# Opening the expert accumulators on PSUM banks whose written-bits earlier matmuls and transposes leave set, with the matching ACT and semaphore order

A Trainium2 kernel in raw Bass, reviewed for correctness before it was run.

## The reference

~~~python
import math
import jax, jax.numpy as jnp
from jax import lax
import numpy as np
D_MODEL = 1024
BATCH = 1
SEQ = 256
DEPTH = 2
CHUNK = 64
Q_BLOCK = 128
EPS = 1e-6
A_HEADS = 4
A_DK = 64
A_DV = 2 * A_DK
B_HEADS = 4
B_DH = 64
IDX_HEADS = 8
IDX_DIM = 32
DSA_TOPK_MAX = 256
C_HEADS = 4
C_Q_LORA = 256
C_KV_LORA = 128
C_NOPE = 32
C_ROPE = 16
C_DV = 64
ROPE_THETA = 10000.0
REL_BUCKETS = 32
REL_MAX_DIST = 128
N_GROUPS = 4
EXPERTS_PER_GROUP = 8
N_EXPERTS = N_GROUPS * EXPERTS_PER_GROUP
TOP_K_IN_GROUP = 2
D_EXPERT = 512
MOE_BLOCK = 256
IN_SPLITS = (A_HEADS * 2 * A_DK, A_HEADS * 2 * A_DK, A_HEADS * A_DV,
             B_HEADS * B_DH, B_HEADS * B_DH, B_HEADS * B_DH,
             IDX_HEADS * IDX_DIM, IDX_DIM, IDX_HEADS,
             C_Q_LORA, C_KV_LORA, C_ROPE)
D_IN = sum(IN_SPLITS)
D_MIX = A_HEADS * A_DV + B_HEADS * B_DH + C_HEADS * C_DV
kernel_name = "hymba_style_diff_dsa_mla_hiermoe"
def _rms_norm(x, g):
    xf = x.astype(jnp.float32)
    y = xf * lax.rsqrt(jnp.mean(xf * xf, axis=-1, keepdims=True) + EPS)
    return (y * g.astype(jnp.float32)).astype(x.dtype)
def _t5_bucket(rel):
    half = REL_BUCKETS // 2
    exact = half // 2
    ret = jnp.where(rel > 0, half, 0)
    n = jnp.abs(rel)
    nf = jnp.maximum(n, 1).astype(jnp.float32)
    large = exact + (jnp.log(nf / exact) / math.log(REL_MAX_DIST / exact) * (half - exact)).astype(jnp.int32)
    large = jnp.minimum(large, half - 1)
    return ret + jnp.where(n < exact, n, large)
def _chunk_mask(q0, n_keys):
    t = q0 + jnp.arange(Q_BLOCK)
    s = jnp.arange(n_keys)
    return (s[None, :] // CHUNK) <= (t[:, None] // CHUNK)
def _rel_bias(table, q0, n_keys):
    t = q0 + jnp.arange(Q_BLOCK)
    s = jnp.arange(n_keys)
    b = table[_t5_bucket(s[None, :] - t[:, None])]
    return jnp.transpose(b, (2, 0, 1)).astype(jnp.float32)
def _rope_tables(seq):
    pos = jnp.arange(seq, dtype=jnp.float32)
    inv = ROPE_THETA ** (-jnp.arange(0, C_ROPE, 2, dtype=jnp.float32) / C_ROPE)
    ang = pos[:, None] * inv[None, :]
    return jnp.cos(ang), jnp.sin(ang)
def _rope(x, cos, sin):
    xf = x.astype(jnp.float32)
    x1, x2 = jnp.split(xf, 2, axis=-1)
    return jnp.concatenate([x1 * cos - x2 * sin, x1 * sin + x2 * cos], axis=-1).astype(x.dtype)
def _diff_attention(q, k, v, lam, lam_init, sub_gain, table):
    seq = q.shape[1]
    outs = []
    for q0 in range(0, seq, Q_BLOCK):
        n_keys = q0 + Q_BLOCK
        logits = jnp.einsum('bqhmd,bkhmd->bhmqk', q[:, q0:n_keys], k[:, :n_keys],
                            preferred_element_type=jnp.float32) * (A_DK ** -0.5)
        logits = logits + _rel_bias(table, q0, n_keys)[None, :, None]
        logits = jnp.where(_chunk_mask(q0, n_keys), logits, -jnp.inf)
        p = jax.nn.softmax(logits, axis=-1)
        a = p[:, :, 0] - lam * p[:, :, 1]
        outs.append(jnp.einsum('bhqk,bkhd->bqhd', a.astype(v.dtype), v[:, :n_keys]))
    o = jnp.concatenate(outs, axis=1)
    return _rms_norm(o, sub_gain) * (1.0 - lam_init)
def _dsa_attention(q, k, v, q_idx, k_idx, w_idx, table):
    seq = q.shape[1]
    topk = min(DSA_TOPK_MAX, seq // 4)
    outs = []
    for q0 in range(0, seq, Q_BLOCK):
        q1 = q0 + Q_BLOCK
        n_idx = max(q1, topk)
        t = q0 + jnp.arange(Q_BLOCK)
        s = jnp.arange(n_idx)
        adm = (s[None, :] // CHUNK) <= (t[:, None] // CHUNK)
        dots = jnp.einsum('bqhd,bkd->bqhk', q_idx[:, q0:q1], k_idx[:, :n_idx],
                          preferred_element_type=jnp.float32) * (IDX_DIM ** -0.5)
        w = w_idx[:, q0:q1].astype(jnp.float32) * (IDX_HEADS ** -0.5)
        score = jnp.einsum('bqh,bqhk->bqk', w, jax.nn.relu(dots))
        score = jnp.where(adm[None], score, -jnp.inf)
        vals, sel = lax.top_k(score, topk)
        valid = jnp.isfinite(vals)
        k_sel = jax.vmap(lambda kk, ii: kk[ii])(k, sel)
        v_sel = jax.vmap(lambda vv, ii: vv[ii])(v, sel)
        bias = table[_t5_bucket(sel - t[None, :, None])].astype(jnp.float32)
        logits = jnp.einsum('bqhd,bqkhd->bqhk', q[:, q0:q1], k_sel,
                            preferred_element_type=jnp.float32) * (B_DH ** -0.5)
        logits = logits + jnp.swapaxes(bias, 2, 3)
        logits = jnp.where(valid[:, :, None, :], logits, -jnp.inf)
        p = jax.nn.softmax(logits, axis=-1)
        outs.append(jnp.einsum('bqhk,bqkhd->bqhd', p.astype(v.dtype), v_sel))
    return jnp.concatenate(outs, axis=1)
def _mla(c_q, c_kv, k_r, q_gain, kv_gain, w_uq, w_ukv, cos, sin):
    bsz, seq, _ = c_q.shape
    q = (_rms_norm(c_q, q_gain) @ w_uq).reshape(bsz, seq, C_HEADS, C_NOPE + C_ROPE)
    q_nope = q[..., :C_NOPE]
    q_rope = _rope(q[..., C_NOPE:], cos[:, None], sin[:, None])
    kv = (_rms_norm(c_kv, kv_gain) @ w_ukv).reshape(bsz, seq, C_HEADS, C_NOPE + C_DV)
    k_nope, v = kv[..., :C_NOPE], kv[..., C_NOPE:]
    k_rope = _rope(k_r, cos, sin)
    scale = (C_NOPE + C_ROPE) ** -0.5
    outs = []
    for q0 in range(0, seq, Q_BLOCK):
        n_keys = q0 + Q_BLOCK
        logits = (jnp.einsum('bqhd,bkhd->bhqk', q_nope[:, q0:n_keys], k_nope[:, :n_keys],
                             preferred_element_type=jnp.float32)
                  + jnp.einsum('bqhr,bkr->bhqk', q_rope[:, q0:n_keys], k_rope[:, :n_keys],
                               preferred_element_type=jnp.float32)) * scale
        logits = jnp.where(_chunk_mask(q0, n_keys), logits, -jnp.inf)
        p = jax.nn.softmax(logits, axis=-1)
        outs.append(jnp.einsum('bhqk,bkhd->bqhd', p.astype(v.dtype), v[:, :n_keys]))
    return jnp.concatenate(outs, axis=1)
def _hier_moe(x, w_group, b_group, w_expert, b_expert, w_gate, w_up, w_down):
    bsz, seq, d = x.shape
    n = bsz * seq
    xf = x.reshape(n, d)
    xr = xf.astype(jnp.float32)
    g_prob = jax.nn.softmax(xr @ w_group.astype(jnp.float32) + b_group.astype(jnp.float32), axis=-1)
    g_p, g_sel = lax.top_k(g_prob, 1)
    e_logits = (xr @ w_expert.astype(jnp.float32) + b_expert.astype(jnp.float32))
    e_logits = e_logits.reshape(n, N_GROUPS, EXPERTS_PER_GROUP)
    e_logits = jnp.take_along_axis(e_logits, g_sel[:, :, None], axis=1)[:, 0]
    e_p, e_sel = lax.top_k(jax.nn.softmax(e_logits, axis=-1), TOP_K_IN_GROUP)
    gate = g_p * e_p / jnp.sum(e_p, axis=-1, keepdims=True)
    expert = g_sel * EXPERTS_PER_GROUP + e_sel
    n_assign = n * TOP_K_IN_GROUP
    flat_e = expert.reshape(-1)
    flat_tok = jnp.repeat(jnp.arange(n), TOP_K_IN_GROUP)
    flat_gate = gate.reshape(-1)
    order = jnp.argsort(flat_e)
    se, stok, sgate = flat_e[order], flat_tok[order], flat_gate[order]
    counts = jnp.bincount(flat_e, length=N_EXPERTS)
    padded = (counts + MOE_BLOCK - 1) // MOE_BLOCK * MOE_BLOCK
    pad_end = jnp.cumsum(padded)
    pad_start = pad_end - padded
    raw_start = jnp.cumsum(counts) - counts
    dest = pad_start[se] + (jnp.arange(n_assign) - raw_start[se])
    n_rows = (n_assign + MOE_BLOCK - 1) // MOE_BLOCK * MOE_BLOCK + N_EXPERTS * MOE_BLOCK
    n_blocks = n_rows // MOE_BLOCK
    buf = jnp.zeros((n_rows, d), x.dtype).at[dest].set(xf[stok])
    blk_e = jnp.minimum(jnp.searchsorted(pad_end, jnp.arange(n_blocks) * MOE_BLOCK, side='right'),
                        N_EXPERTS - 1)
    def expert_block(args):
        xb, e = args
        h = jax.nn.silu(xb @ w_gate[e]) * (xb @ w_up[e])
        return h @ w_down[e]
    y = lax.map(expert_block, (buf.reshape(n_blocks, MOE_BLOCK, d), blk_e)).reshape(n_rows, d)
    y = y[dest] * sgate[:, None].astype(y.dtype)
    out = jax.ops.segment_sum(y, stok, num_segments=n)
    return out.reshape(bsz, seq, d)
def setup_inputs(seed: int = 0) -> dict:
    key = jax.random.key(seed)
    ks = jax.random.split(key, 24)
    f32 = jnp.float32
    def nrm(k, shape, scale):
        return jax.random.normal(k, shape, f32) * scale
    def gain(k, shape):
        return 1.0 + 0.02 * jax.random.normal(k, shape, f32)
    return {
        "x": nrm(ks[0], (BATCH, SEQ, D_MODEL), 1.0),
        "w_in": nrm(ks[1], (DEPTH, D_MODEL, D_IN), D_MODEL ** -0.5),
        "w_out": nrm(ks[2], (DEPTH, D_MIX, D_MODEL), D_MIX ** -0.5),
        "norm_mix": gain(ks[3], (DEPTH, D_MODEL)),
        "norm_ffn": gain(ks[4], (DEPTH, D_MODEL)),
        "rel_bias": nrm(ks[5], (REL_BUCKETS, A_HEADS + B_HEADS), 0.5),
        "lam_q1": nrm(ks[6], (DEPTH, A_DK), 0.1),
        "lam_k1": nrm(ks[7], (DEPTH, A_DK), 0.1),
        "lam_q2": nrm(ks[8], (DEPTH, A_DK), 0.1),
        "lam_k2": nrm(ks[9], (DEPTH, A_DK), 0.1),
        "diff_subln": gain(ks[10], (DEPTH, A_DV)),
        "mla_q_norm": gain(ks[11], (DEPTH, C_Q_LORA)),
        "mla_kv_norm": gain(ks[12], (DEPTH, C_KV_LORA)),
        "w_uq": nrm(ks[13], (DEPTH, C_Q_LORA, C_HEADS * (C_NOPE + C_ROPE)), C_Q_LORA ** -0.5),
        "w_ukv": nrm(ks[14], (DEPTH, C_KV_LORA, C_HEADS * (C_NOPE + C_DV)), C_KV_LORA ** -0.5),
        "w_group": nrm(ks[15], (DEPTH, D_MODEL, N_GROUPS), D_MODEL ** -0.5),
        "b_group": nrm(ks[16], (DEPTH, N_GROUPS), 0.01),
        "w_expert": nrm(ks[17], (DEPTH, D_MODEL, N_EXPERTS), D_MODEL ** -0.5),
        "b_expert": nrm(ks[18], (DEPTH, N_EXPERTS), 0.01),
        "w_gate": nrm(ks[19], (DEPTH, N_EXPERTS, D_MODEL, D_EXPERT), D_MODEL ** -0.5),
        "w_up": nrm(ks[20], (DEPTH, N_EXPERTS, D_MODEL, D_EXPERT), D_MODEL ** -0.5),
        "w_down": nrm(ks[21], (DEPTH, N_EXPERTS, D_EXPERT, D_MODEL), D_EXPERT ** -0.5),
        "norm_final": gain(ks[22], (D_MODEL,)),
    }
def reference(x, w_in, w_out, norm_mix, norm_ffn, rel_bias, lam_q1, lam_k1, lam_q2, lam_k2,
              diff_subln, mla_q_norm, mla_kv_norm, w_uq, w_ukv, w_group, b_group, w_expert,
              b_expert, w_gate, w_up, w_down, norm_final):
    bsz, seq, _ = x.shape
    cos, sin = _rope_tables(seq)
    split_at = np.cumsum(IN_SPLITS)[:-1].tolist()
    table_a = rel_bias[:, :A_HEADS]
    table_b = rel_bias[:, A_HEADS:]
    for l in range(DEPTH):
        h = _rms_norm(x, norm_mix[l])
        z = h @ w_in[l]
        (aq, ak, av, bq, bk, bv, iq, ik, iw, cq, ckv, ckr) = jnp.split(z, split_at, axis=-1)
        lam_init = 0.8 - 0.6 * math.exp(-0.3 * l)
        lam = (jnp.exp(jnp.sum(lam_q1[l].astype(jnp.float32) * lam_k1[l].astype(jnp.float32)))
               - jnp.exp(jnp.sum(lam_q2[l].astype(jnp.float32) * lam_k2[l].astype(jnp.float32)))
               + lam_init)
        ya = _diff_attention(aq.reshape(bsz, seq, A_HEADS, 2, A_DK),
                             ak.reshape(bsz, seq, A_HEADS, 2, A_DK),
                             av.reshape(bsz, seq, A_HEADS, A_DV),
                             lam, lam_init, diff_subln[l], table_a)
        yb = _dsa_attention(bq.reshape(bsz, seq, B_HEADS, B_DH),
                            bk.reshape(bsz, seq, B_HEADS, B_DH),
                            bv.reshape(bsz, seq, B_HEADS, B_DH),
                            iq.reshape(bsz, seq, IDX_HEADS, IDX_DIM), ik, iw, table_b)
        yc = _mla(cq, ckv, ckr, mla_q_norm[l], mla_kv_norm[l], w_uq[l], w_ukv[l], cos, sin)
        mix = jnp.concatenate([ya.reshape(bsz, seq, -1), yb.reshape(bsz, seq, -1),
                               yc.reshape(bsz, seq, -1)], axis=-1)
        x = x + mix @ w_out[l]
        x = x + _hier_moe(_rms_norm(x, norm_ffn[l]), w_group[l], b_group[l], w_expert[l],
                          b_expert[l], w_gate[l], w_up[l], w_down[l])
    return _rms_norm(x, norm_final)
_drawn_inputs = setup_inputs
def setup_inputs(seed=0):
    import zlib
    import numpy as np
    out = dict(_drawn_inputs(seed))
    spreads = {}
    factors = {'mla_q_norm': 4.51,
     'mla_kv_norm': 3.78,
     'b_group': 4.081,
     'b_expert': 3.679,
     'norm_final': 8.009,
     'lam_q2': 4.663}
    for name, (base, spread) in spreads.items():
        noise = np.random.default_rng([zlib.crc32(name.encode()), seed]).standard_normal(out[name].shape)
        drawn = base * np.exp(spread * noise) if base else spread * noise
        out[name] = __import__('jax').numpy.asarray(drawn.astype(out[name].dtype))
    for name, factor in factors.items():
        out[name] = (out[name] * factor).astype(out[name].dtype)
    return out
~~~

## The kernel before

This version passed the check below.

Parts that the change does not touch are left out, as marked.

~~~python
import math
from contextlib import ExitStack
import numpy as np
import concourse.bass as bass
from concourse import mybir
ALU = mybir.AluOpType
ACT = mybir.ActivationFunctionType
AX = mybir.AxisListType
F32 = mybir.dt.float32
BF16 = mybir.dt.bfloat16
U32 = mybir.dt.uint32
I32 = mybir.dt.int32
P = 128
D_MODEL, SEQ, DEPTH, CHUNK = 1024, 256, 2, 64
EPS = 1e-6
A_HEADS, A_DK = 4, 64
A_DV = 2 * A_DK
B_HEADS, B_DH = 4, 64
IDX_HEADS, IDX_DIM = 8, 32
TOPK = min(256, SEQ // 4)
C_HEADS, C_Q_LORA, C_KV_LORA, C_NOPE, C_ROPE, C_DV = 4, 256, 128, 32, 16, 64
ROPE_THETA = 10000.0
REL_BUCKETS, REL_MAX_DIST = 32, 128
N_GROUPS, PER_GROUP, D_EXPERT = 4, 8, 512
N_EXPERTS = N_GROUPS * PER_GROUP
R_EXP = 8
R_COLS = R_EXP + N_EXPERTS
TOK = SEQ // P
KD = D_MODEL // P
KE = D_EXPERT // P
SLOTS = 8
SLOT = KD * 512
CAP = 32
QUAD = P // CAP
HALF = D_EXPERT // 2
BODY = 8
ROUNDS = N_EXPERTS // BODY
MORE = SEQ // CAP - 1
MOST_OVER = (PER_GROUP * SEQ - 1) // CAP
OVER = -(-MOST_OVER // 8) * 8
OVER_PARTS = 4
NEG = -1e30
FULL = 3e38
TAKEN = -FULL
ABSENT = 512
AQ, AK, AV, BQ, BK, BV, IQ, IK, IW, CQ, CKV, CKR = np.cumsum(
    [0, 512, 512, 512, 256, 256, 256, 256, 32, 8, 256, 128]).tolist()
D_IN = CKR + C_ROPE
WIN_CHUNKS = ((IK, D_IN), (BV, IK), (BQ, BV), (AQ, AK), (AK, AV), (AV, BQ))
R5 = D_IN - IK
C_ID, C_HALF, C_TRI, C_ONE, C_PLACE, C_IOTA0 = 0, 128, 144, 272, 400, 432
C_COS, C_SIN, C_LAM, C_THR, C_CODE = 464, 496, 528, 532, 539
C_FIRST = C_TRI
C_ALL = C_CODE + N_EXPERTS * MORE + 1
LINE = SEQ + P
STEPS = ([("C", p, t) for t in range(2) for p in range(2)]
         + [("B", p, t) for t in range(2) for p in range(2)]
         + [("A", h, t) for t in range(2) for h in range(A_HEADS)])
NS = len(STEPS)
PJ_EV = 9 + 4
TR_EV = 2 + 8 + 2 + NS + 1
MIX_TURN = 14
RMS = 7
PARTS = 5
# ... lines 65 to 95 left out
PLACES, LATE = 3, 3
AHEAD = PLACES + 1
LAST = N_EXPERTS - 1
LAST_STEPS = ((0, 4), (4, 8))
REFILLS = {0: (0, 1), 1: (1, 2), 3: (2, 4)}
def place(e):
    return e if e < AHEAD else LATE if e == LAST else (e - AHEAD) % PLACES
FILLS = [sum(place(e) == i for e in range(N_EXPERTS)) for i in range(PLACES + 1)]
# ... lines 104 to 114 left out
GU_LOADS = {1: 2, 2: 3, LAST: 0}
D_LOADS = {1: 1, 2: 3, AHEAD: 1, AHEAD + 1: 1, LAST - 2: 1, LAST - 1: 1}
# ... lines 117 to 143 left out
def trunk(nc, x_d, w_in_d, w_out_d, norm_mix, norm_ffn, bias_d, lam_q1, lam_k1, lam_q2, lam_k2,
# ... lines 145 to 147 left out
    with ctx:
        def sb(name, n, dt=F32):
            return ctx.enter_context(nc.sbuf_tensor(name, [P, n], dt))[:, :]
        def sem(name):
            return ctx.enter_context(nc.semaphore(name))
        def psum(name):
            return ctx.enter_context(nc.psum_tensor(name, [P, 2, 512], F32))[:, :, :]
# ... lines 155 to 356 left out
        def _(sp):
            n5, half = D_IN - IK, KD // 2
            def first_experts(l):
# ... lines 360 to 371 left out
                sp.dma_start(gu_place[1][:, half:], gu[1][:, half:]).then_inc(gu_full[1], 16)
                sp.wait_ge(lg_done, at(l, NS, 8))
                sp.dma_start(spare[3], down[LATE][:, 3]).then_inc(spare_full[3], 16)
                sp.wait_ge(win_used[5], l + 1)
                sp.dma_start(d_place[1], down[1]).then_inc(d_full[1], 16)
                sp.wait_ge(pj_done, at(l, PJ_EV, PJ_EV))
                sp.dma_start(spare[0], down[LATE][:, 0]).then_inc(spare_full[0], 16)
                sp.wait_ge(ssq_ready, l * RMS + 5)
                sp.dma_start(gu_place[LATE], gu[LATE]).then_inc(gu_full[LATE], 16)
                sp.dma_start(d_place[2][:, KE // 2:], down[2][:, KE // 2:]).then_inc(d_full[2], 16)
                sp.wait_ge(wout_used[1], l + 1)
                sp.dma_start(gu_place[2][:, half:], gu[2][:, half:]).then_inc(gu_full[2], 16)
                sp.wait_ge(upper_spent, l + 1)
                sp.dma_start(gu_place[2][:, half // 2:half], gu[2][:, half // 2:half]).then_inc(gu_full[2], 16)
                sp.wait_ge(wout_used[0], l + 1)
                sp.dma_start(gu_place[2][:, 0:half // 2], gu[2][:, 0:half // 2]).then_inc(gu_full[2], 16)
                for t in range(TOK):
                    sp.wait_ge(sums_open, at(l, TOK, t + 1))
                    sp.wait_ge(rows_ready, at(l, 2 * TOK, 2 * t + 2))
                    sp.dma_start(d_place[2][:, t], down[2][:, t]).then_inc(d_full[2], 16)
                again = gu[AHEAD]
                for n, (a, b) in enumerate(REFILLS.values()):
                    sp.wait_ge(steps_used, at(l, len(REFILLS), n + 1))
                    sp.dma_start(gu_place[0][:, a:b], again[:, a:b]).then_inc(refill_in, 16)
                sp.wait_ge(gu_used[0], at(l, FILLS[0], 1))
                sp.dma_start(gu_place[0][:, 4:], again[:, 4:]).then_inc(gu_full[0], 16)
            def turned(t):
                sp.dma_start(x_turned[:, t].rearrange("p j s -> p (j s)"), x_turned_d[t]).then_inc(turned_in[t], 16)
            turned(0)
            for i in range(2):
# ... lines 402 to 473 left out
            for t in range(TOK):
                sp.wait_ge(hn_ready, t + 1)
                sp.wait_ge(hn_upper_ready, t + 1)
                sp.dma_start(out_tiled[t], rows[:, t, :]).then_inc(out_done, 16)
            sp.wait_ge(out_done, 16 * TOK)
        @block.gpsimd
        def _(pool):
# ... lines 481 to 489 left out
            pool.sem_inc(zero_ready, 1)
            def rms_of(own, base, n, a, b, add_eps=False):
                pool.wait_ge(ssq_ready, base + n)
                pool.sem_inc(passed["pool"], 1)
# ... lines 494 to 527 left out
        def _(act):
# ... lines 529 to 542 left out
            for l in range(DEPTH):
                n_pj, n_tr = [0], [0]
                def pj_wait(frees=None):
                    act.wait_ge(pj_done, at(l, PJ_EV, n_pj[0] + 1))
                    n_pj[0] += 1
                    if frees is not None:
                        act.sem_inc(win_used[frees], 1)
                    return pj[:, (n_pj[0] - 1) % 2]
                def tr_wait():
                    act.wait_ge(tr_done, at(l, TR_EV, n_tr[0] + 1))
                    n_tr[0] += 1
                    return tr[:, (n_tr[0] - 1) % 2]
                def pair(i, frees=None):
                    copy(zT[:, i:i + 2, :], pj_wait(frees).rearrange("p (i s) -> p i s", i=2)).then_inc(pj_read, 1)
# ... lines 557 to 562 left out
                def exp(s):
                    kind, _, t = STEPS[s]
                    act.wait_ge(maxed, at(l, NS, s + 1))
                    if s >= 2:
                        act.wait_ge(tr_done, at(l, TR_EV, turn_of(s - 2) + 1))
# ... lines 568 to 621 left out
                map_pair(4); turned(0); turned(1); exp(2); exp(3)
                copy(av[:, 0, :], pj_wait()).then_inc(pj_read, 1)
                turned(2); turned(3); exp(4); exp(5)
                map_pair(2, 3); turned(4); turned(5); exp(6); exp(7); turned(6); turned(7); exp(8); exp(9)
                map_pair(6, 4); turned(8); turned(9); exp(10); exp(11)
                copy(av[:, 1, :], pj_wait(5)).then_inc(pj_read, 1)
                turned(10); turned(11); exp(12); exp(13); turned(12); turned(13)
                mixT(0)
                exp(14); exp(15); turned(14); turned(15)
                mixT(1)
                assert n_pj[0] == PJ_EV and n_tr[0] == TR_EV, (n_pj, n_tr)
                def open_sum(t, half):
                    act.wait_ge(sums_zeroed, at(l, 4, 2 + 2 * half))
                    act.wait_ge(x_added, at(l, PARTS, (2, PARTS)[t] if half == 0 else 2 + t))
                    return copy(acc[t][half], x[:, t, 512 * half:512 * half + 512].rearrange("p (i c) -> p i c", i=2))
                def router_in_T(n, dst, src):
                    act.wait_ge(xnT_done, at(l, PARTS, n))
                    copy(dst, src.rearrange("p (j s) -> p j s", s=P)).then_inc(xnT_read, 1)
                def gate_exps(t):
                    act.wait_ge(gmax_ready, at(l, TOK, t + 1))
                    nc.scalar.activation(gexp[:, 4 * t:4 * t + 4], glog[:, t, 0:4], ACT.Exp,
                                         bias=ngmax[:, t:t + 1], accum_out=gsum[:, t:t + 1]).then_inc(gexped, 1)
                    act.wait_ge(emax_ready, at(l, TOK, t + 1))
                    nc.scalar.activation(ge[:, t:t + 1], shifted[:, t:t + 1], ACT.Exp).then_inc(eexped, 1)
                for t in range(TOK):
                    here = slice(t * P, (t + 1) * P)
                    if t == 0:
                        router_in_T(1, xT[:, 0:4, here], tr[:, 0])
                        router_in_T(2, xnT_up[:, t], tr[:, 1])
                    else:
                        router_in_T(3, xnT_up[:, t], pj[:, 1])
                        router_in_T(4, xT[:, 0:2, here], tr[:, 1, 0:SEQ])
                        router_in_T(5, xT[:, 2:4, here], tr[:, 0, 0:SEQ])
                        open_sum(1, 0)
                        open_sum(0, 0)
                        open_sum(0, 1).then_inc(sums_open, 1)
                    act.wait_ge(x_added, at(l, PARTS, (2, PARTS)[t]))
                    act.wait_ge(rms_ready, l * RMS + 6 + t)
                    for half in range(2):
                        p = slice(64 * half, 64 * half + 64)
                        copy(rows[:, t, :].rearrange("q (j p) -> q p j", j=KD)[:, p, :],
                             x[:, t, 512 * half:512 * half + 512].rearrange("q (p j) -> q p j", j=KD),
                             scale=rms[:, 14 + t:15 + t]).then_inc(rows_ready, 1)
                    if t == 1:
                        open_sum(1, 1).then_inc(sums_open, 1)
                    else:
                        gate_exps(0)
                def neg_exp(b):
                    return nc.scalar.activation(e_neg, h_ps[:, :, 0:2, :].rearrange("p c h s -> p c (h s)"),
                                                ACT.Exp, scale=-1.0)
                for m in range(ROUNDS):
                    r = l * ROUNDS + m
                    def gathered(q):
                        for j in range(KD):
                            if m == 0 and q == 0 and j == 4:
                                gate_exps(1)
                            if j % 4 == 0:
                                act.wait_ge(wide_done, at(r, WIDE, gather_use(q) + j // 4))
# ... lines 680 to 687 left out
                    def y_out(e):
                        act.wait_ge(wide_done, at(r, WIDE, y_use(e)))
                        act.sem_inc(d_used[place(m * BODY + e)], 1)
                        copy(y, tr[:, 0, 0:SEQ]).then_inc(wide_read, 1)
                    def last_y_out(e):
                        act.wait_ge(lower_down, l + 1)
                        copy(y[0:64], tr[0:64, 0, 0:SEQ]).then_inc(lower_y, 1)
                        act.wait_ge(wide_done, at(r, WIDE, y_use(e)))
                        act.sem_inc(d_used[place(m * BODY + e)], 1)
                        copy(y[64:128], tr[64:128, 1, 0:SEQ]).then_inc(wide_read, 1)
                    if m == ROUNDS - 1:
                        act.wait_ge(over_ready, l + 1)
# ... lines 700 to 702 left out
                        with act.If(more > 0):
                            with act.Fori(0, more) as k:
# ... lines 705 to 713 left out
                                act.wait_ge(o_wide, i * 2 + 2)
                                copy(y, tr[:, 0, 0:SEQ]).then_inc(o_wide_read, 1)
                    gathered(0)
                    products_out(0)
# ... lines 718 to 744 left out
            for t in range(TOK):
                act.wait_ge(rms_ready, DEPTH * RMS + t + 1)
                act.wait_ge(end_weighted, (1, 4)[t])
                copy(rows[:, t, 512:], rows[:, t, 512:], scale=rms[:, t:t + 1]).then_inc(hn_upper_ready, 1)
        @block.vector
        def _(dve):
# ... lines 751 to 754 left out
            for l in range(DEPTH):
# ... lines 756 to 770 left out
                for t in range(TOK):
                    dve.wait_ge(rms_ready, rbase + t + 1)
                    v.tensor_scalar(diag[:, t], ident, rms[:, t:t + 1], None, ALU.mult).then_inc(diag_ready, 1)
                for t in range(TOK):
                    dve.wait_ge(rms_spread, at(l, TOK, t + 1))
# ... lines 776 to 868 left out
                def front(s):
# ... lines 870 to 872 left out
                    add = {"A": lambda: spread(bias[:, i, keys(t)], 1, 2), "C": lambda: spread(bias[:, 8, keys(t)], 1, 2),
                           "B": lambda: bias[:, 4 + i:8:2, keys(t)]}[kind]()
                    dve.wait_ge(lg_done, at(l, NS, s + 1))
                    if s >= 2:
                        dve.wait_ge(exped, at(l, NS, s - 1))
                    lt = logit[:, s % 2, 0:2 * n].rearrange("p (m k) -> p m k", m=2)
                    v.scalar_tensor_tensor(out=lt, in0=lg[:, s % 2, 0:2 * n].rearrange("p (m k) -> p m k", m=2),
                                           scalar=scale, in1=add, op0=ALU.mult, op1=ALU.add).then_inc(lg_read, 1)
                    dve.wait_ge(lg_read, at(l, NS, s + 1))
                    if kind == "B":
                        own.link(v.tensor_tensor(lt, lt, spread(score[t], 1, 2), ALU.add))
                    v.tensor_reduce(nmax[:, s % 2, :], lt, AX.X, ALU.max, negate=True).then_inc(maxed, 1)
                def combine(s):
                    kind, i, t = STEPS[s]
                    n = nk(t)
                    dve.wait_ge(exped, at(l, NS, s + 1))
                    own.mark(v.reciprocal(rden[:, s % 4, :], den[:, s % 2, :]))
                    own.after()
# ... lines 891 to 940 left out
                def add_half(t, half):
                    dve.wait_ge(wo_done, at(l, PARTS, 2 * t + 2 - half))
                    if t == TOK - 1:
                        dve.sem_inc(wout_used[half], 1)
                    v.tensor_tensor(part(t, half), pj[:, half], part(t, half), ALU.add).then_inc(x_added, 1)
                def add_last(i):
                    src = (pj, tr)[i][:, 0, 0:SEQ]
# ... lines 948 to 1114 left out
                else:
                    dve.wait_ge(acc_done, at(l, 2 * TOK, 2 * TOK))
                    dve.wait_ge(final_in, 16)
                    for t, half, squared_first in ((0, 1, 0), (0, 0, 1), (1, 0, 1), (1, 1, 3)):
                        dve.wait_ge(ssq_ready, DEPTH * RMS + squared_first)
                        v.tensor_tensor(rows[:, t, 512 * half:512 * half + 512].rearrange("p (i c) -> p i c", i=2), acc[t][half],
                                        gain_end[:, 512 * half:512 * half + 512].rearrange("p (i c) -> p i c", i=2), ALU.mult).then_inc(end_weighted, 1)
            for t in range(TOK):
                dve.wait_ge(rms_ready, DEPTH * RMS + t + 1)
                dve.wait_ge(end_weighted, (2, 3)[t])
                v.tensor_scalar(rows[:, t, 0:512], rows[:, t, 0:512], rms[:, t:t + 1], None, ALU.mult).then_inc(hn_ready, 1)
        @block.tensor
        def _(pe):
            mm, turn_ = nc.tensor.matmul, nc.tensor.transpose
            pe.sem_inc(over_free, 1)
            pe.wait_ge(zero_ready, 1)
            for l in range(DEPTH):
                n_pj, n_tr = [0], [0]
                def pj_bank():
                    n = n_pj[0]
                    n_pj[0] += 1
                    if n >= 2:
                        pe.wait_ge(pj_read, at(l, PJ_EV, n - 1))
                    return pj[:, n % 2]
                def tr_bank():
                    n = n_tr[0]
                    n_tr[0] += 1
                    if n >= 2:
                        pe.wait_ge(tr_read, at(l, TR_EV, n - 1))
                    return tr[:, n % 2]
                def turn_x(t, half):
                    bank = tr_bank() if t == 0 else lg[:, half]
                    for j in range(4):
                        f = (4 * half + j) * P
                        ins = turn_(bank[:, j * P:(j + 1) * P], rows[:, t, f:f + P], ident)
                    ins.then_inc(tr_done if t == 0 else mix_turned, 1)
                def arrived(i):
                    pe.wait_ge(win_full[i], 16 * (l + 1))
                def weights(i, n=512):
                    return chunk(i, n)
                def columns(out, w):
                    for j in range(KD):
                        ins = mm(out, w[:, j], xT[:, j, :], start=(j == 0), stop=(j == KD - 1))
                    return ins
                def z_rows(out, i, n, c, m, t, src=xT):
                    for j in range(KD):
                        ins = mm(out, src[:, j, t * P:(t + 1) * P], weights(i, n)[:, j, c:c + m],
                                 start=(j == 0), stop=(j == KD - 1))
                    return ins
                def pair(i, c):
                    bank = pj_bank()
                    columns(bank[:, 0:SEQ], weights(i)[:, :, c:c + P])
                    columns(bank[:, SEQ:2 * SEQ], weights(i)[:, :, c + P:c + 2 * P]).then_inc(pj_done, 1)
                def logits(s):
                    if s >= 2:
                        pe.wait_ge(lg_read, at(l, NS, s))
                    for m in range(2):
                        for u in (s, s + 1):
                            kind, i, t = STEPS[u]
                            n = nk(t)
                            if kind == "A":
                                a, q, k, d = 64 * (i % 2), zT[:, 2 * (i // 2) + m, :], zT[:, 4 + 2 * (i // 2) + m, :], A_DK
                            elif kind == "B":
                                a, q, k, d = 64 * i, zT[:, 8 + m, :], zT[:, 10 + m, :], B_DH
                            else:
                                a, q, k, d = 64 * i, qcT[:, m, :], kcT[:, m, :], C_NOPE + C_ROPE
                            ins = mm(lg[:, u % 2, m * n:(m + 1) * n], q[a:a + d, t * P:(t + 1) * P], k[a:a + d, 0:n],
                                     start=True, stop=True)
                            if m == 1:
                                ins.then_inc(lg_done, 1)
                def turn_p(s):
                    kind, i, t = STEPS[s]
                    pe.wait_ge(mixed_p, at(l, NS, s + 1))
                    bank = tr_bank()
                    for b in range((1 if kind == "A" else 2) * (t + 1)):
                        ins = turn_(bank[:, b * P:(b + 1) * P], prob[:, s % 2, b * P:(b + 1) * P], ident)
                    ins.then_inc(tr_done, 1)
                def values_pair(s):
                    kind, _, t = STEPS[s]
                    pe.wait_ge(tr_read, at(l, TR_EV, turn_of(s + 1) + 1))
                    pe.wait_ge(pv_read, at(l, PV_USES, use_of(s) - 1))
                    n = nk(t)
                    bank = pv[:, use_of(s) % 2]
                    vv = bv if kind == "B" else vC
                    for m in range(2):
                        for k in range(t + 1):
                            for i in range(2):
                                h = i + 2 * m
                                ins = mm(bank[64 * i:64 * i + 64, m * P:(m + 1) * P], vv[:, k, 64 * h:64 * h + 64],
                                         pT[:, (s + i) % 2, m * n + k * P:m * n + (k + 1) * P],
                                         start=(k == 0), stop=(k == t), tile_position=(0, 64 * i), skip_group_check=True)
                    ins.then_inc(pv_done, 1)
                def values(s):
                    kind, i, t = STEPS[s]
                    pe.wait_ge(tr_read, at(l, TR_EV, turn_of(s) + 1))
                    pe.wait_ge(pv_read, at(l, PV_USES, use_of(s) - 1))
                    bank = pv[:, use_of(s) % 2]
                    for k in range(t + 1):
                        ins = mm(bank[:, 0:P], pT[:, s % 2, k * P:(k + 1) * P], av[:, k, i * P:(i + 1) * P],
                                 start=(k == 0), stop=(k == t))
                    ins.then_inc(pv_done, 1)
                for _ in range(8 if l == 0 else 4):
                    mm(tr[:, 0], zeros[:, 0:P], zeros[:, P:P + 512], start=True, stop=True)
                def turn_in(t):
                    pe.wait_ge(x_summed, at(l - 1, TOK, t + 1))
                    pe.wait_ge(x_copied, at(l - 1, TOK, t + 1))
                    for half in range(2):
                        for j in range(4):
                            ins = turn_((tr, pv)[t][:, half, j * P:(j + 1) * P], x_steps[:, t, 4 * half + j], ident)
                        ins.then_inc(xt_done, 1)
                if l > 0:
# ... lines 1226 to 1235 left out
                for t in range(TOK):
                    bank = pj_bank()
                    for half in range(2):
                        if t == 1 and l == 0 and half == 1:
# ... lines 1240 to 1243 left out
                        for j in range(4 * half, 4 * half + 4):
                            if t == 0 and l == 0 and j in (0, 2):
                                pe.wait_ge(quarter_in[j // 2], 16)
                            ins = mm(bank[:, 0:R5], xT_raw[:, j, t * P:(t + 1) * P],
                                     weights(0, n5)[:, j, :], start=(j == 0), stop=(j == KD - 1))
                    ins.then_inc(pj_done, 1)
# ... lines 1250 to 1252 left out
                def turn_keys():
                    bank = pj_bank()
                    pe.wait_ge(ik_spread, l + 1)
                    for t in range(TOK):
                        ins = turn_(bank[:, t * P:(t + 1) * P], ik4[:, t, :], ident)
                    ins.then_inc(pj_done, 1)
                def index_dots(u):
# ... lines 1260 to 1280 left out
                for t in range(TOK):
                    pe.wait_ge(cn_ready, at(l, 2, t + 1))
                    bank = tr_bank()
                    for k in range(3):
                        ins = turn_(bank[:, k * P:(k + 1) * P], cn[:, t, k * P:(k + 1) * P], ident)
                    ins.then_inc(tr_done, 1)
                columns(bq_bank[:, SEQ:2 * SEQ], weights(2)[:, :, P:2 * P]).then_inc(pj_done, 1)
# ... lines 1288 to 1300 left out
                for pad in (qpad, kpad):
                    bank = tr_bank()
                    for g in range(2):
                        for t in range(TOK):
                            ins = turn_(bank[:, g * SEQ + t * P:g * SEQ + (t + 1) * P],
                                        pad[:, t, 2 * g:2 * g + 2, :].rearrange("p h d -> p (h d)"), ident)
                    ins.then_inc(tr_done, 1)
                arrived(3)
# ... lines 1309 to 1314 left out
                arrived(5)
                bank = pj_bank()
                z_rows(bank, 5, 512, 0, 512, 0).then_inc(pj_done, 1)
                values_pair(0); turn_p(2); turn_p(3)
                pe.wait_ge(pj_read, at(l, PJ_EV, 7))
# ... lines 1320 to 1340 left out
                def turn_mix(t):
                    pe.wait_ge(mix_ready, at(l, 2, t + 1))
                    if t == 1:
                        pe.wait_ge(lg_read, at(l, NS, NS))
                    turn_x(t, 0)
                def out_upper(t, half):
# ... lines 1347 to 1352 left out
                    for k in range(KD // 2, KD):
                        mm(pj[:, half], mixT_up[:, t, k - KD // 2, :], chunk(6 + half, 512)[:, k, :], start=(k == KD // 2), stop=False)
                def out_lower(t, half):
                    if t == 0:
                        pe.wait_ge(tr_read, at(l, TR_EV, turn_of(MIX_TURN)))
                    else:
                        pe.wait_ge(mix_read, l + 1)
                    for k in range(KD // 2):
                        ins = mm(pj[:, half], xT[:, k, t * P:(t + 1) * P], chunk(6 + half, 512)[:, k, :],
                                 start=False, stop=(k == KD // 2 - 1))
                    ins.then_inc(wo_done, 1)
                def turn_xn(t, half):
                    pe.wait_ge(x_added, at(l, PARTS, 2 + t))
                    if t == 0:
                        pe.wait_ge(tr_read, at(l, TR_EV, TR_EV))
                    for j in range(4):
                        f = 512 * half + j * P
                        ins = turn_((tr, pj)[t][:, half, j * P:(j + 1) * P], x[:, t, f:f + P], ident)
                    ins.then_inc(xnT_done, 1)
                def out_last(upper):
                    if upper:
                        pe.wait_ge(x_added, at(l, PARTS, 2))
                    for i, bank in enumerate((pj[:, 0, 0:SEQ], tr[:, 0, 0:SEQ])):
                        for k in range(KD // 2):
                            src = mixT_up[:, 1, k, :] if upper else xT[:, k, P:2 * P]
                            ins = mm(bank, src, chunk(6, 512)[:, k + KD // 2 * upper, SEQ * i:SEQ * (i + 1)],
                                     start=upper and k == 0, stop=not upper and k == KD // 2 - 1)
                        if upper and i == 1:
                            ins.then_inc(upper_spent, 1)
                        if not upper:
# ... lines 1383 to 1385 left out
                def turn_last(i):
                    pe.wait_ge(x_added, at(l, PARTS, 4 + i))
                    for j in range(2):
                        f = SEQ * i + j * P
                        ins = turn_(tr[:, 1 - i, j * P:(j + 1) * P], x[:, 1, f:f + P], ident)
                    ins.then_inc(xnT_done, 1)
                def router(t, half, first):
# ... lines 1393 to 1407 left out
                turn_mix(0)
                values(12); values(13)
                out_lower(0, 1)
                turn_p(14); turn_p(15)
                out_lower(0, 0)
                values(14); values(15)
                tri, ones = con[:, C_TRI:C_TRI + P], con[:, C_ONE:C_ONE + P]
                def gather_first(t, j0, j1):
                    for j in range(j0, j1):
                        ins = mm(wide_ps[:, j * P:(j + 1) * P], rows[:, t, j * P:(j + 1) * P], pick[:, t, :],
                                 start=(t == 0 and j % (KD // 2) == 0), stop=(t == TOK - 1), skip_group_check=True)
                    return ins
                def zero_sum(i):
                    mm(sums[i], zeros[:, 0:P], zeros[:, P:P + 512], start=True, stop=False,
                       skip_group_check=True).then_inc(sums_zeroed, 1)
                out_upper(1, 1)
                turn_mix(1)
                turn_xn(0, 0)
                turn_xn(0, 1)
                out_lower(1, 1)
                router(0, 0, True)
                router(0, 1, False)
                out_last(True)
                pe.wait_ge(chosen0_ready, l + 1)
                mm(pv[:, 0, 64:96], tri, chosen[:, 0, :], start=True, stop=True)
                mm(pv[:, 0, 96:128], ones, chosen[:, 0, :], start=False, stop=False, skip_group_check=True
                   ).then_inc(pos_done, 1)
                turn_xn(1, 1)
                out_last(False)
                turn_last(0)
                zero_sum(1)
                zero_sum(0)
                zero_sum(2)
                turn_last(1)
                router(1, 0, False)
                zero_sum(3)
                pe.wait_ge(picked0, l + 1)
                pe.wait_ge(rows_ready, at(l, 2 * TOK, 2))
                gather_first(0, 0, KD)
                def keep_warm(n):
                    for _ in range(n):
                        mm(sums[0], zeros[:, 0:P], zeros[:, P:P + 512], start=False, stop=False,
                           skip_group_check=True)
                pe.wait_ge(chosen_ready, l + 1)
                mm(pv[:, 0, 96:128], tri, chosen[:, 1, :], start=False, stop=True, skip_group_check=True).then_inc(pos_done, 1)
                mm(pv[:, 1, 64:96], ones, chosen[:, 0, :], start=True, stop=False)
                mm(pv[:, 1, 64:96], ones, chosen[:, 1, :], start=False, stop=True).then_inc(cnt_done, 1)
                def gather(n):
                    last = []
                    for j in range(KD):
                        for t in range(TOK):
                            ins = mm(wide_ps[:, j * n:(j + 1) * n], rows[:, t, j * P:(j + 1) * P], pick[:, t, 0:n],
                                     start=(t == 0), stop=(t == TOK - 1))
                        if j % (KD // 2) == KD // 2 - 1:
                            last.append(ins)
                    return last
                def gate_up(both, c, gathered=None, signal=False, in_pieces=False, steps=range(KD)):
                    for j in steps:
                        for n, (first, _) in enumerate(LAST_STEPS):
# ... lines 1467 to 1472 left out
                        for i in range(4):
                            w = both[:, j, D_EXPERT * (i // 2):D_EXPERT * (i // 2 + 1)].rearrange("p (d c) -> p d c", c=KE)[:, :, KE // 2 * (i % 2):KE // 2 * (i % 2) + KE // 2]
                            ins = mm(gu_ps[i * CAP:(i + 1) * CAP, :], xg[:, j, c:c + CAP], w,
                                     start=(j == 0), stop=(j == KD - 1), tile_position=(0, i * CAP),
                                     skip_group_check=True)
                        if signal and j in REFILLS:
                            ins.then_inc(steps_used, 1)
                    return ins
                def turns(i):
                    by_step = h_rows.rearrange("q (p c) -> q c p", c=HALF // P)
                    for c in range(HALF // P):
                        turn_(h_ps[:, c].rearrange("p h s -> p (h s)"), by_step[:, c], ident)
                    for t in range(TOK):
                        for k in range(KE):
                            ins = mm(pgt_ps[k * CAP:(k + 1) * CAP, t * P:(t + 1) * P], pgate[:, t, i, :], ident,
                                     start=True, stop=True, tile_position=(0, k * CAP), skip_group_check=True)
                    return ins
                def down_last(b):
                    def part(k, i):
                        return mm(tr[i * CAP:(i + 1) * CAP, i // 2, 0:SEQ], hid[:, b, k % 2, k // 2, :],
                                  spare[k][:, SEQ * i:SEQ * (i + 1)], start=(k == 0), stop=(k == KE - 1),
                                  tile_position=(0, i * CAP), skip_group_check=True)
                    for k in range(KE - 1):
                        pe.wait_ge(last_in[k], 16 * (l + 1))
# ... lines 1497 to 1504 left out
                def down(rows_of, b):
                    for k in range(KE):
                        for i in range(4):
                            ins = mm(tr[i * CAP:(i + 1) * CAP, 0, 0:SEQ], hid[:, b, k % 2, k // 2, :],
                                     rows_of[k][:, SEQ * i:SEQ * (i + 1)], start=(k == 0), stop=(k == KE - 1),
                                     tile_position=(0, i * CAP), skip_group_check=True)
                    return ins
                def scatter(b, last=False, places=range(4)):
                    for t in range(TOK):
                        for i in places:
                            r = slice(i * CAP, (i + 1) * CAP)
                            ins = mm(sums[i][:, SEQ * t:SEQ * (t + 1)], pgT[r, b, t, :], y[r, :],
                                     start=False, stop=last, tile_position=(i * CAP, 0), skip_group_check=True)
                            if last and t == TOK - 1:
                                ins.then_inc(acc_done, 1)
                    return ins
                for m in range(ROUNDS):
# ... lines 1522 to 1565 left out
                        if e > 0:
                            pe.wait_ge(pgt_read, at(r, BODY, e))
                        turns(i).then_inc(h_done, 1)
                    def down_of(e):
                        rows_of = down_landed(m * BODY + e)
                        pe.wait_ge(hid_ready, at(r, BODY, e + 1))
                        pe.wait_ge(wide_read, at(r, READS, y_read(e) - 1))
                        down(rows_of, e % 2).then_inc(wide_done, 1)
                    def add(e):
                        pe.wait_ge(pgt_read, at(r, BODY, e + 1))
                        pe.wait_ge(wide_read, at(r, READS, y_read(e)))
                        if m == 0 and e == 0:
                            pe.wait_ge(sums_open, at(l, TOK, TOK))
                        scatter(e % 2)
                    def down_and_add_last(e):
                        pe.wait_ge(hid_ready, at(r, BODY, e + 1))
                        pe.wait_ge(wide_read, at(r, READS, y_read(e) - 1))
                        down_last(e % 2)
                        pe.wait_ge(pgt_read, at(r, BODY, e + 1))
                        pe.wait_ge(lower_y, l + 1)
                        scatter(e % 2, True, range(2))
                        pe.wait_ge(wide_read, at(r, READS, y_read(e)))
                        scatter(e % 2, True, range(2, 4))
                    if m == ROUNDS - 1:
                        pe.wait_ge(over_ready, l + 1)
# ... lines 1591 to 1642 left out
ARENA = 12448
SMALL = 9
ROUTING = 4
WIDE = 2 * 2 + BODY
READS = 2 * KD + BODY
PAIRS = 4
PV_USES = 3 + PAIRS + NS // 2
# ... lines 1650 to 1663 left out
_INS = ["x", "w_in_chunks", "w_out_halves", "norm_mix", "norm_ffn", "bias_rows", "lam_q1", "lam_k1", "lam_q2", "lam_k2",
# ... lines 1665 to 1678 left out
def kernel(**inputs):
# ... lines 1680 to 1689 left out
    args = [nc.dram_tensor(n, a.shape, mybir.dt.from_np(a.dtype), kind="ExternalInput").ap()
            for n, a in arrays.items()]
    out = nc.dram_tensor("out", (1, SEQ, D_MODEL), F32, kind="ExternalOutput").ap()
# ... lines 1693 to 1696 left out
~~~

## The change

The four full-bank zero matmuls that opened the expert sums are dropped. Instead, the last users of the four banks (logits, mix transpose, normalised-input transpose, last output projection) are flagged so that they leave the written-bits set, and one half-bank zero matmul covers the remaining columns. ACT can then seed the upper output half with `x` early, while it waits for the router. `sums_open` and `sums_zeroed` drop to one increment per layer.

~~~diff
--- before.py
+++ after.py
@@ -385,9 +385,9 @@
                 sp.dma_start(gu_place[2][:, half // 2:half], gu[2][:, half // 2:half]).then_inc(gu_full[2], 16)
                 sp.wait_ge(wout_used[0], l + 1)
                 sp.dma_start(gu_place[2][:, 0:half // 2], gu[2][:, 0:half // 2]).then_inc(gu_full[2], 16)
                 for t in range(TOK):
-                    sp.wait_ge(sums_open, at(l, TOK, t + 1))
+                    sp.wait_ge(sums_open, l + 1)
                     sp.wait_ge(rows_ready, at(l, 2 * TOK, 2 * t + 2))
                     sp.dma_start(d_place[2][:, t], down[2][:, t]).then_inc(d_full[2], 16)
                 again = gu[AHEAD]
                 for n, (a, b) in enumerate(REFILLS.values()):
@@ -630,9 +630,12 @@
                 exp(14); exp(15); turned(14); turned(15)
                 mixT(1)
                 assert n_pj[0] == PJ_EV and n_tr[0] == TR_EV, (n_pj, n_tr)
                 def open_sum(t, half):
-                    act.wait_ge(sums_zeroed, at(l, 4, 2 + 2 * half))
+                    if half == 0:
+                        act.wait_ge(sums_zeroed, l + 1)
+                    else:
+                        act.wait_ge(lg_read, at(l, NS, NS))
                     act.wait_ge(x_added, at(l, PARTS, (2, PARTS)[t] if half == 0 else 2 + t))
                     return copy(acc[t][half], x[:, t, 512 * half:512 * half + 512].rearrange("p (i c) -> p i c", i=2))
                 def router_in_T(n, dst, src):
                     act.wait_ge(xnT_done, at(l, PARTS, n))
@@ -652,20 +655,19 @@
                         router_in_T(3, xnT_up[:, t], pj[:, 1])
                         router_in_T(4, xT[:, 0:2, here], tr[:, 1, 0:SEQ])
                         router_in_T(5, xT[:, 2:4, here], tr[:, 0, 0:SEQ])
                         open_sum(1, 0)
-                        open_sum(0, 0)
-                        open_sum(0, 1).then_inc(sums_open, 1)
+                        open_sum(0, 0).then_inc(sums_open, 1)
                     act.wait_ge(x_added, at(l, PARTS, (2, PARTS)[t]))
                     act.wait_ge(rms_ready, l * RMS + 6 + t)
                     for half in range(2):
                         p = slice(64 * half, 64 * half + 64)
                         copy(rows[:, t, :].rearrange("q (j p) -> q p j", j=KD)[:, p, :],
                              x[:, t, 512 * half:512 * half + 512].rearrange("q (p j) -> q p j", j=KD),
                              scale=rms[:, 14 + t:15 + t]).then_inc(rows_ready, 1)
-                    if t == 1:
-                        open_sum(1, 1).then_inc(sums_open, 1)
-                    else:
+                    if t == 0:
+                        open_sum(0, 1)
+                        open_sum(1, 1)
                         gate_exps(0)
                 def neg_exp(b):
                     return nc.scalar.activation(e_neg, h_ps[:, :, 0:2, :].rearrange("p c h s -> p c (h s)"),
                                                 ACT.Exp, scale=-1.0)
@@ -1141,13 +1143,16 @@
                     n_tr[0] += 1
                     if n >= 2:
                         pe.wait_ge(tr_read, at(l, TR_EV, n - 1))
                     return tr[:, n % 2]
+                def turn_into(bank, j, src):
+                    return mm(bank[:, j * P:(j + 1) * P], src, ident, start=(j == 0), stop=True, is_transpose=True,
+                              skip_group_check=True)
                 def turn_x(t, half):
                     bank = tr_bank() if t == 0 else lg[:, half]
                     for j in range(4):
                         f = (4 * half + j) * P
-                        ins = turn_(bank[:, j * P:(j + 1) * P], rows[:, t, f:f + P], ident)
+                        ins = turn_into(bank, j, rows[:, t, f:f + P])
                     ins.then_inc(tr_done if t == 0 else mix_turned, 1)
                 def arrived(i):
                     pe.wait_ge(win_full[i], 16 * (l + 1))
                 def weights(i, n=512):
@@ -1178,9 +1183,9 @@
                                 a, q, k, d = 64 * i, zT[:, 8 + m, :], zT[:, 10 + m, :], B_DH
                             else:
                                 a, q, k, d = 64 * i, qcT[:, m, :], kcT[:, m, :], C_NOPE + C_ROPE
                             ins = mm(lg[:, u % 2, m * n:(m + 1) * n], q[a:a + d, t * P:(t + 1) * P], k[a:a + d, 0:n],
-                                     start=True, stop=True)
+                                     start=(m == 0), stop=True, skip_group_check=True)
                             if m == 1:
                                 ins.then_inc(lg_done, 1)
                 def turn_p(s):
                     kind, i, t = STEPS[s]
@@ -1366,9 +1371,9 @@
                     if t == 0:
                         pe.wait_ge(tr_read, at(l, TR_EV, TR_EV))
                     for j in range(4):
                         f = 512 * half + j * P
-                        ins = turn_((tr, pj)[t][:, half, j * P:(j + 1) * P], x[:, t, f:f + P], ident)
+                        ins = turn_into((tr, pj)[t][:, half], j, x[:, t, f:f + P])
                     ins.then_inc(xnT_done, 1)
                 def out_last(upper):
                     if upper:
                         pe.wait_ge(x_added, at(l, PARTS, 2))
@@ -1416,11 +1421,8 @@
                     for j in range(j0, j1):
                         ins = mm(wide_ps[:, j * P:(j + 1) * P], rows[:, t, j * P:(j + 1) * P], pick[:, t, :],
                                  start=(t == 0 and j % (KD // 2) == 0), stop=(t == TOK - 1), skip_group_check=True)
                     return ins
-                def zero_sum(i):
-                    mm(sums[i], zeros[:, 0:P], zeros[:, P:P + 512], start=True, stop=False,
-                       skip_group_check=True).then_inc(sums_zeroed, 1)
                 out_upper(1, 1)
                 turn_mix(1)
                 turn_xn(0, 0)
                 turn_xn(0, 1)
@@ -1434,14 +1436,12 @@
                    ).then_inc(pos_done, 1)
                 turn_xn(1, 1)
                 out_last(False)
                 turn_last(0)
-                zero_sum(1)
-                zero_sum(0)
-                zero_sum(2)
+                mm(sums[0][:, SEQ:], zeros[:, 0:P], zeros[:, P:P + SEQ], start=False, stop=False,
+                   skip_group_check=True).then_inc(sums_zeroed, 1)
                 turn_last(1)
                 router(1, 0, False)
-                zero_sum(3)
                 pe.wait_ge(picked0, l + 1)
                 pe.wait_ge(rows_ready, at(l, 2 * TOK, 2))
                 gather_first(0, 0, KD)
                 def keep_warm(n):
@@ -1574,9 +1574,9 @@
                     def add(e):
                         pe.wait_ge(pgt_read, at(r, BODY, e + 1))
                         pe.wait_ge(wide_read, at(r, READS, y_read(e)))
                         if m == 0 and e == 0:
-                            pe.wait_ge(sums_open, at(l, TOK, TOK))
+                            pe.wait_ge(sums_open, l + 1)
                         scatter(e % 2)
                     def down_and_add_last(e):
                         pe.wait_ge(hid_ready, at(r, BODY, e + 1))
                         pe.wait_ge(wide_read, at(r, READS, y_read(e) - 1))
~~~

## The check

The check is the build for the chip, then a run in the instruction-level simulator with its race detector on. The run must end, and the outputs must be finite and agree with the reference within bounds. The ways it can end:

A. it passes
B. a data race: two accesses to the same memory (SBUF, PSUM or DRAM) that nothing orders, a PSUM bank conflict among them
C. a semaphore race: a wait that different increments can meet, or an increment or clear that is not ordered with a wait and can change what the wait sees
D. deadlock or hang: instructions wait on each other for ever, whether the build finds the cycle, the simulator stops, or the run times out
E. NaN or inf turns up in an output or on the way
F. wrong values: finite, but they differ from the reference by more than the check allows
G. a read of memory that was never written or still holds another tile's data, or an access out of bounds
H. the build refuses the kernel: no space, an operand or instruction that the hardware rules do not allow, or a check of the builder such as low-precision accumulation
I. the chip stops the program with an error

## The review, before the run

`acc[t][half]` spans two banks. From `add_last`, `out_last` and the new `lg_read` wait, `sums` appears to be pj0, pj1, lg0, lg1. `scatter` uses `start=False`, so all 512 columns of each bank need their bit set on all partitions. ACT's copy of `x` cannot set it (Trainium skill, "PSUM — Partial Sum Buffer").

**Written-bits, bank by bank**
- lg1: the last writer is `logits(14)` with u=15, t=1, n=256. m=0 starts and sets columns 0–255. m=1 now has `start=(m == 0)`, so it overwrites cleared bits and sets 256–511. With the old flag, the first half would have been left clear.
- The m/u interleave is harmless because u selects the bank. For t=0, n=128, the m=1 half also lands on cleared bits.
- lg0: `turn_x(1, 0)` comes after `lg_read` reaches NS. Four `turn_into` calls start only at j=0, so 4×128 columns are set.
- pj1: `turn_xn(1, 1)` uses the same scheme. Nothing visible starts a group there afterwards.
- pj0: `out_last(True)` starts the bank and sets 0–255 only. `mm(sums[0][:, SEQ:], …, start=False)` meets cleared bits, writes zeros and sets 256–511. Stale bytes or NaN there are not added.
- The later `keep_warm` adds zeros on full bits, as before.

Everything rests on an fp32 transpose setting bits and honouring `start=False`. The same page reports that an fp32 transpose sets them, unlike a 2-byte one. `rows` is stored by a plain sync-queue DMA to the F32 output, and `x` is transposed into F32 PSUM, so both are fp32. `gather_first` already relies on a whole-bank clear followed by `start=False`.

**Ordering on the banks**
- lg, half 1: ACT waits for `lg_read` NS, after DVE's last read. The PE transpose into lg0 is consumed by `mixT(1)`, earlier in ACT's own stream. ACT's read of lg0 followed by its own write is FIFO on one engine, with other copies between. PE writes lg again only in `scatter`.
- pj1: `router_in_T(3)` has waited for the transpose and read the bank before `open_sum(1, 0)`.
- pj0: `turn_last(0)` waits for `x_added` 4, so DVE has read the bank before the zero matmul. ACT then waits for `sums_zeroed` l+1 and `x_added` 5.
- `open_sum(0, 0).then_inc(sums_open, 1)` is now the last of the four in ACT order, so one increment covers all seeds.

**Semaphore counts**
- `sums_open`: 1 per layer. SP waits for l+1 twice and PE once.
- `sums_zeroed`: 1 per layer. Both half-0 opens wait for l+1.
- No stale `at(l, TOK, …)` wait on `sums_open` is visible.

**Reuse of `x` by the expert load**
- SP loads `d_place[2][:, t]` after `sums_open` l+1 and `rows_ready` 2 or 4. If that place overlays `x`, all seeds and the matching row copies have finished. PE's transposes of `x` were consumed by `router_in_T(5)` before the last seeds.

**Progress**
- `open_sum(1, 1)` now makes ACT wait for `x_added` 3 before `gate_exps(0)`. The adds run (0,1), (0,0), (1,1), so 3 is the right value for `x[:, 1, 512:]`.
- PE issues `out_lower(1, 1)` before `router(0, 0)`, needing only `mix_read`, which `mixT(1)` should give. A deadlock would need DVE to wait for `gexped` of tile 0 before `add_half(1, 1)`. That order is not visible, but the projection is available before any router logits, so the early add is the natural order.

**Shapes and group checks**
- `turn_into` computes src.T @ ident, the same as `transpose`. The half-bank matmul is 128×256 on both sides. Groups that now span start and non-start pieces carry `skip_group_check=True`.

Least trusted place: `turn_into` with `start=False`, whose bits must survive to `scatter` on lg0 and pj1. If they did not, `x` would be overwritten and the values would be wrong. The documented fp32 behaviour supports it.

A 77%, B 5%, C 1%, D 5%, E 1%, F 7%, G 1%, H 3%, I 0%.

Forecast: A.

## The result

The version failed with a data race.

~~~text
RaceCondition: Single-core race (core 0)
WRITE(lg) without proper synchronization with prior op READ(lg) which is Activation instruction #95, but this WRITE is only synchronized with Activation instructions through #94.
Prior Instruction I-832 : ACT Activation wait:S[mix_turned]>=1 out=[dt.float32@xT_set+128:[[2048, 128], [256, 4], [1, 128]]] in=[dt.float32@lg_set:[[1024, 128], [1, 512]], 0, dt.float32@gsub_set:[[1, 128], [1, 1]], 0] func=ActivationFunctionType.Copy  update:S[mix_read]++1
Current Instruction I-843 : ACT Activation wait:S[x_added]>=2 out=[dt.float32@lg_set:[[1024, 128], [512, 2], [1, 256]]] in=[dt.float32@ring_xb_set+33280:[[37120, 128], [1, 512]], 0, 1, 0] func=ActivationFunctionType.Copy 
~~~

## The repair

A later version passed the same check. Against the failing version:

~~~diff
--- before.py
+++ after.py
@@ -627,20 +627,22 @@
                 copy(av[:, 1, :], pj_wait(5)).then_inc(pj_read, 1)
                 turned(10); turned(11); exp(12); exp(13); turned(12); turned(13)
                 mixT(0)
                 exp(14); exp(15); turned(14); turned(15)
                 mixT(1)
                 assert n_pj[0] == PJ_EV and n_tr[0] == TR_EV, (n_pj, n_tr)
                 def open_sum(t, half):
                     if half == 0:
                         act.wait_ge(sums_zeroed, l + 1)
+                        act.wait_ge(xnT_read, at(l, PARTS, 3))
                     else:
                         act.wait_ge(lg_read, at(l, NS, NS))
+                        act.wait_ge(mix_read, l + 1)
                     act.wait_ge(x_added, at(l, PARTS, (2, PARTS)[t] if half == 0 else 2 + t))
                     return copy(acc[t][half], x[:, t, 512 * half:512 * half + 512].rearrange("p (i c) -> p i c", i=2))
                 def router_in_T(n, dst, src):
                     act.wait_ge(xnT_done, at(l, PARTS, n))
                     copy(dst, src.rearrange("p (j s) -> p j s", s=P)).then_inc(xnT_read, 1)
                 def gate_exps(t):
                     act.wait_ge(gmax_ready, at(l, TOK, t + 1))
                     nc.scalar.activation(gexp[:, 4 * t:4 * t + 4], glog[:, t, 0:4], ACT.Exp,
                                          bias=ngmax[:, t:t + 1], accum_out=gsum[:, t:t + 1]).then_inc(gexped, 1)
~~~

## Why

**The fault.** The first half-1 seed of `open_sum` writes the `lg` banks without waiting for the scalar engine's own earlier read of the first of them; the repair adds that wait there. The message names two Activation instructions.

- **The read, I-832.** It waits for `mix_turned` 1, reads 512 columns at the start of `lg`, writes `xT` and increments `mix_read`. PE's `turn_x(1, 0)` fills `lg[:, 0]` and increments `mix_turned`, so this is the copy that `mixT(1)` makes. Its body is left out, but the semaphores identify it.
- **The write, I-843.** It waits for `x_added` 2 and writes 256 columns in each of the two `lg` banks. That is `open_sum(0, 1)` in layer 0: with t = 0 and half = 1, `2 + t` is 2.

The write covers columns that the read takes from the first bank. In ACT's program the read comes first, but no semaphore carries its completion to the write. The waits between them:

- `router_in_T(1, …)` and `router_in_T(2, …)` wait for `xnT_done`. PE issues `turn_xn(0, 0)` and `turn_xn(0, 1)` before `out_lower(1, 1)`, the first place after `turn_mix(1)` where PE waits for `mix_read`. Those transposes wait only for `x_added` 2 and `tr_read` TR_EV.
- `x_added` 2 comes from `add_half(0, 0)`, which waits for `wo_done` 2·0+2−0 = 2. `out_lower(0, …)` produces that, and takes the branch without `mix_read`.
- `lg_read` NS is DVE's last read of the logits. PE waits for it before `turn_x(1, 0)` writes the bank, so it lies before I-832 and says nothing about it.
- `rms_ready` comes from code left out. The message shows that it does not cover the read either.

ACT has therefore observed its own progress only through #94, and the read is #95. The last `tr_read` copy comes just before `mixT(1)` in ACT's order, which fits that number.

**Why the earlier version was clean.** `open_sum(0, 1)` waited for `sums_zeroed`, at(l, 4, 4). PE raised that after `out_lower(1, 1)` had executed `pe.wait_ge(mix_read, l + 1)`. The order ran from ACT's read, through PE, back to ACT. The change removed that detour and moved the seed ahead, into t = 0. The other seed, `open_sum(1, 1)`, waits for `x_added` 3. That follows `wo_done` 3, and so `out_lower(1, 1)` and its `mix_read` wait, so it is covered.

**The repair.** `act.wait_ge(mix_read, l + 1)` in the half-1 branch removes the reported race. `mix_read` is incremented on completion of the read itself, so the write cannot start earlier. This is a real ordering edge, and it leaves the seeds early.

`act.wait_ge(xnT_read, at(l, PARTS, 3))` guards a different pair: the read of `pj[:, 1]` in `router_in_T(3, …)` against the half-0 seeds. It has nothing to do with the message. The run stopped at I-843, before those seeds, so it does not show whether that pair was also unordered. The passing version put `zero_sum(1)` at the same point of PE's stream. If `sums[1]` is `pj[:, 1]`, the PE waits before that point may already cover the read. Some of those lines are left out, and no run with the `mix_read` wait but without this one is shown.

The altered `start` flags, `turn_into`, the half-bank zero matmul and the `sums_open` counts are untouched by the repair, and the repaired version passes with them.

## On a chip

Probably only the checker objects: ScalarE's queue is strict FIFO (Trainium skill, "PSUM — Partial Sum Buffer"), and at least four ACT instructions, two router copies and two row copies, stand between the read and the write. The same-engine hazards that the skill measured on the Vector engine and ScalarE (there an accumulator output used as the next instruction's `scale`) are reads after a write, so a write after a read on ScalarE is not settled there, and no chip run is shown.

## The review in hindsight

The review found the exact pair and let it go: "ACT's read of lg0 followed by its own write is FIFO on one engine, with other copies between." It assumed that program order on one engine counts as an ordering for the race detector, and closed the suspicion without a semaphore.

The visible code argues against that, though for a read after a write. DVE waits on its own increment in `front`: `dve.wait_ge(lg_read, at(l, NS, s + 1))` directly follows the DVE instruction that raises `lg_read`. The pair `own.mark` and `own.after` in `combine` is in the same style.

The removed line was the other clue. The old `sums_zeroed` wait ran through PE's `pe.wait_ge(mix_read, l + 1)` in `out_lower`, which tied the seed to ACT's read. The review cited `lg_read` NS as the replacement, but PE waits for that value before it even writes the data that ACT reads. Tracing `x_added` 2 back through `wo_done` 2 to the t = 0 branch of `out_lower` would have shown that no `mix_read` wait was left on that path; only code left out, such as that behind `rms_ready`, could still have carried one.

Its account of the written-bits and counts is consistent with the later version, which passes with them unchanged.

## What to carry to other kernels

When a wait is removed or replaced by an earlier one, list every edge it carried, including those that run through another engine back to the issuing engine's own earlier reads. Two ACT instructions that touch the same PSUM bytes, one of them writing, still needed a semaphore path or an explicit drain in this check, even for a write after a read with other instructions between. Show that the new wait is raised after the old access completes; a semaphore about the same buffer may belong to an earlier use of it.
